# A change to a kernel

A Trainium2 kernel in raw Bass. Each change is traced through the code before it is run; then its result is given, and at the end why.

## The inputs

From the reference program:

~~~python
D_MODEL = 1024
BATCH = 1
SEQ = 256
DEPTH = 1
HEAD_DIM = 64
DIFF_WIDTH = D_MODEL // 2
DIFF_V_DIM = 2 * HEAD_DIM
N_DIFF_HEADS = DIFF_WIDTH // DIFF_V_DIM
MOBA_WIDTH = D_MODEL - DIFF_WIDTH
N_MOBA_HEADS = MOBA_WIDTH // HEAD_DIM
MIX_WIDTH = DIFF_WIDTH + MOBA_WIDTH
DQ_COLS = N_DIFF_HEADS * 2 * HEAD_DIM
DK_COLS = N_DIFF_HEADS * 2 * HEAD_DIM
DV_COLS = N_DIFF_HEADS * DIFF_V_DIM
MQ_COLS = N_MOBA_HEADS * HEAD_DIM
MK_COLS = N_MOBA_HEADS * HEAD_DIM
MV_COLS = N_MOBA_HEADS * HEAD_DIM
IN_WIDTH = DQ_COLS + DK_COLS + DV_COLS + MQ_COLS + MK_COLS + MV_COLS
Q_BLOCK = 128
MOBA_Q_BLOCK = 64
MOBA_BLOCK = 256
MOBA_TOPK = 3
N_BUCKETS = 32
MAX_DISTANCE = 128
N_BIAS_HEADS = N_DIFF_HEADS + N_MOBA_HEADS
N_GROUPS = 4
EXPERTS_PER_GROUP = 8
N_EXPERTS = N_GROUPS * EXPERTS_PER_GROUP
EXPERT_TOPK = 2
EXPERT_FF = D_MODEL // 2
EPS = 1e-6
NEG = -1e30
kernel_name = "hymba_diff_moba_hmoe_block"
_drawn_inputs = setup_inputs
def setup_inputs(seed: int = 0) -> dict:
    key = jax.random.key(seed)
    ks = jax.random.split(key, 24)
    f32 = jnp.float32
    nrm = lambda k, shape, s: jax.random.normal(k, shape, f32) * s
    gain = lambda k, shape: 1.0 + 0.05 * jax.random.normal(k, shape, f32)
    d = D_MODEL
    return {
        "x": nrm(ks[0], (BATCH, SEQ, d), 1.0),
        "c": nrm(ks[1], (BATCH, d), 1.0),
        "w_ada": nrm(ks[2], (DEPTH, d, 6 * d), 0.5 * d ** -0.5),
        "b_ada": nrm(ks[3], (DEPTH, 6 * d), 0.01),
        "pre_mix_gain": gain(ks[4], (DEPTH, d)),
        "post_mix_gain": gain(ks[5], (DEPTH, d)),
        "pre_ffn_gain": gain(ks[6], (DEPTH, d)),
        "post_ffn_gain": gain(ks[7], (DEPTH, d)),
        "w_in": nrm(ks[8], (DEPTH, d, IN_WIDTH), d ** -0.5),
        "lambda_q1": nrm(ks[9], (DEPTH, HEAD_DIM), 0.1),
        "lambda_k1": nrm(ks[10], (DEPTH, HEAD_DIM), 0.1),
        "lambda_q2": nrm(ks[11], (DEPTH, HEAD_DIM), 0.1),
        "lambda_k2": nrm(ks[12], (DEPTH, HEAD_DIM), 0.1),
        "diff_head_gain": gain(ks[13], (DEPTH, DIFF_V_DIM)),
        "w_out": nrm(ks[14], (DEPTH, MIX_WIDTH, d), MIX_WIDTH ** -0.5),
        "rel_bias": nrm(ks[15], (N_BUCKETS, N_BIAS_HEADS), 0.5),
        "w_group": nrm(ks[16], (DEPTH, d, N_GROUPS), d ** -0.5),
        "b_group": nrm(ks[17], (DEPTH, N_GROUPS), 0.01),
        "w_expert": nrm(ks[18], (DEPTH, d, N_EXPERTS), d ** -0.5),
        "b_expert": nrm(ks[19], (DEPTH, N_EXPERTS), 0.01),
        "w_gate": nrm(ks[20], (DEPTH, N_EXPERTS, d, EXPERT_FF), d ** -0.5),
        "w_up": nrm(ks[21], (DEPTH, N_EXPERTS, d, EXPERT_FF), d ** -0.5),
        "w_down": nrm(ks[22], (DEPTH, N_EXPERTS, EXPERT_FF, d), EXPERT_FF ** -0.5),
    }
def setup_inputs(seed=0):
    import zlib
    import numpy as np
    out = dict(_drawn_inputs(seed))
    spreads = {}
    factors = {'post_ffn_gain': 4.15,
     'lambda_q1': 8.0,
     'lambda_k1': 2.767,
     'b_group': 3.262,
     'b_expert': 2.959}
    for name, (base, spread) in spreads.items():
        noise = np.random.default_rng([zlib.crc32(name.encode()), seed]).standard_normal(out[name].shape)
        drawn = base * np.exp(spread * noise) if base else spread * noise
        out[name] = jnp.asarray(drawn.astype(out[name].dtype))
    for name, factor in factors.items():
        out[name] = (out[name] * factor).astype(out[name].dtype)
    return out
~~~

## The kernel

This version passes the check below. Parts that the changes do not touch are left out, as marked.

~~~python
import math
from contextlib import ExitStack
import concourse.bass as bass
from concourse import mybir
P = 128
SEQ, D = 256, 1024
TT = SEQ // P
DC = D // P
HEAD = 64
N_DIFF, N_MOBA = 4, 8
N_BIAS = N_DIFF + N_MOBA
PAIRS = N_DIFF + N_MOBA // 2
N_BUCKETS, MAX_DISTANCE = 32, 128
N_GROUPS, PER_GROUP = 4, 8
N_EXPERTS = N_GROUPS * PER_GROUP
FF = D // 2
# ... lines 17 to 19 left out
UW = 2048
RING = 12
AHEAD = 2
IN_FLIGHT = 3
HALF = 512
UPE = 6
UPT = 2 * UPE
SLOTS = 64
PASSES = SEQ // SLOTS
TURNS = N_EXPERTS // 2
LAST_TWO = TURNS // 2 - 1
ONEHOTS = 2 * TT + 1
HALVED = (3, 5)
# ... lines 33 to 39 stand in the diff
    units = halves[0] + halves[1]
    ada2 = [("ada", a, k) for a in (1, 2) for k in range(DC)]
    between = (3, 2, 3, 8)
    for b in range(2, 6):
# ... lines 44 to 47 left out
UNITS = prologue_units()
BASE = len(UNITS)
UNIT_AT = {u: n for n, u in enumerate(UNITS)}
ADA_ORDER = [u for u in UNITS if u[0] == "ada"]
def slot_of(n):
    return n % RING
def uses_of(n):
    return n // RING + 1
# ... lines 56 to 69 left out
def build(nc, x, c, w_ada, b_ada, pre_mix_gain, post_mix_gain, pre_ffn_gain, post_ffn_gain, w_in,
          lambda_q1, lambda_k1, lambda_q2, lambda_k2, diff_head_gain, w_out, rel_bias,
          w_group, b_group, w_expert, b_expert, w_gate, w_up, w_down, out):
    f32, f32r, bf16, i32 = mybir.dt.float32, mybir.dt.float32r, mybir.dt.bfloat16, mybir.dt.int32
    ALU, ACT, AX = mybir.AluOpType, mybir.ActivationFunctionType, mybir.AxisListType
    ctx = ExitStack()
    with ctx:
        def sb(name, shape, dt=f32, at=ctx):
# ... lines 78 to 84 stand in the diff
        ident = sb("ident", [P, P])
        ones = sb("ones", [P, P])
        ident16 = sb("ident16", [P, P], bf16)
        slot_no = sb("slot_no", [P, SLOTS])
# ... lines 89 to 93 left out
        st = sb("st", [P, 64])
        epsb = sb("epsb", [P, 1])
        hgain = sb("hgain", [P, 1])
        gain2 = sb("gain2", [P, DC])
        scol2 = sb("scol2", [P, DC])
        shcol2 = sb("shcol2", [P, DC])
        wr = sb("wr", [P, DC, N_GROUPS + N_EXPERTS])
# ... lines 101 to 119 left out
        S = sb("S", [P, 2, 2, 3 * P], at=early)
        PT = sb("PT", [P, 2, 3 * P], at=early)
        tabT = sb("tabT", [N_BIAS, N_BUCKETS], at=early)
        line = sb("line", [N_BIAS, 3 * P], at=early)
        gain = sb("gain", [P, 3, D], at=early)
        before = gain[:, 0, 0:P]
        upto = gain[:, 0, P:2 * P]
        qkT = sb("qkT", [P, 16, SEQ], at=early)
        MOD = sb("MOD", [P, 6 * D], at=early)
        hT = sb("hT", [P, DC, SEQ], at=early)
        cR, gainR = PT[0:DC, 1, 0:P], PT[0:DC, 1, P:2 * P]
        scaleR, shiftR = PT[0:DC, 1, 2 * P:3 * P], PT[0:DC, 0, 2 * P:3 * P]
# ... lines 132 to 144 stand in the diff
        GU = sb("GU", [P, 2 * FF])
        YH = sb("YH", [P, D], f32r)
        YL = sb("YL", [P, D], f32r)
        gcol = sb("gcol", [P, 2])
        zeros = SG[:].rearrange("p k s -> p (k s)")[:, 0:256]
        junk = W[0][:, 0:D]
        PS = ctx.enter_context(nc.psum_tensor("PS", [P, 8, 512], f32))
# ... lines 152 to 154 left out
        unit_in = [sem(f"unit_in{s}") for s in range(RING)]
        own_in = {v: sem(f"own_in{v}") for v in TWO_HOMES}
        ada_used, first_used, win_used = sem("ada_used"), sem("first_used"), sem("win_used")
        first_in = {n: sem(f"first_in{n}") for n, unit in enumerate(UNITS) if unit[0] == "first"}
# ... lines 159 to 165 left out
        router_in, hgain_in, line_out, toe_in = (sem(n) for n in ("router_in", "hgain_in", "line_out", "toe_in"))
# ... lines 167 to 175 left out
        out_mm, x2_ready, logit_mm, dve_step = (sem(n) for n in ("out_mm", "x2_ready", "logit_mm", "dve_step"))
# ... lines 177 to 187 left out
        zero_ready, high_ready, mid_ready, h3_ready = (
            sem(n) for n in ("zero_ready", "high_ready", "mid_ready", "h3_ready"))
        rest_ready = [sem(f"rest_ready{t}") for t in range(TT)]
        mod_strips, strips_out, mod_turned, col2_ready, wrs_ready, bias_mm, bias_ready = (
            sem(n) for n in ("mod_strips", "strips_out", "mod_turned", "col2_ready", "wrs_ready", "bias_mm", "bias_ready"))
        hT_low, gain2_in = sem("hT_low"), sem("gain2_in")
# ... lines 194 to 215 left out
        def most_tokens(eng):
            eng.wait_ge(placed, 1)
            return eng.value_load(maxcnt[0:1, 0:1], min_val=0, max_val=SEQ)
        def more_passes(eng, most, one_pass, p=1):
# ... lines 220 to 226 left out
        def turns_before(i, odd, p):
            return i * 2 + (odd + TURNS * p)
        def units_before(i, odd, p, u):
            return i * (2 * UPE) + (UPE * odd + u + TURNS * UPE * p)
        def turn_in_pass(i, odd):
            return odd if isinstance(i, int) and i == 0 else 2
        def is_last(i, odd):
            return isinstance(i, int) and i == LAST_TWO and odd == 1
        def unit_of(u, which):
            return 2 * u + which
        def in_own(odd, v, p):
            return p == 0 and v in (ODD_OWN if odd else EVEN_OWN)
        def home(odd, v, p):
# ... lines 240 to 253 stand in the diff
                    eng.wait_ge(half_in[u][which], 16 * (p + 1))
                elif q == (2 if u in HALVED else 0):
                    unit_arrived(eng, LAST_TWO, 1, unit_of(u, which), p)
        def both_used(eng, units):
            eng.wait_ge(unit_used[0], units)
            eng.wait_ge(unit_used[1], units)
# ... lines 260 to 269 stand in the diff
                k = source.shape[1]
                sp.dma_start(W[slot_of(n)][:].rearrange("p (k f) -> p k f", k=k), source).then_inc(unit_in[slot_of(n)], 16)
            def wait_reader(n):
                kind, a, b = UNITS[n]
                if kind == "first":
                    sp.wait_ge(first_used, FIRST_DONE[a, b])
                    if a == 1:
                        sp.wait_ge(scale_mm, b // 2 + 1)
                elif kind == "ada":
                    sp.wait_ge(ada_used, ADA_ORDER.index(UNITS[n]) + 1)
                elif kind == "win":
                    sp.wait_ge(win_used, 2 * (a + 1))
                else:
                    sp.wait_ge(wout_used if a > 1 else out_mm, 1 if a > 1 else TT)
            for n, (kind, a, b) in enumerate(UNITS):
                if n >= RING:
                    wait_reader(n - RING)
                    sp.wait_ge(unit_in[slot_of(n - IN_FLIGHT)], 16 * uses_of(n - IN_FLIGHT))
                elif n >= AHEAD:
                    sp.wait_ge(unit_in[n - AHEAD], 16)
                if kind == "first":
                    at = a * D + b // 2 * HALF
                    rows = w_ada[0].rearrange("(k p) n -> p k n", p=P)[:, 4 * (b % 2):4 * (b % 2) + 4, at:at + HALF]
                    for pair, landed in ((0, first_in[n]), (1, unit_in[n])):
                        sp.dma_start(W[n][:, 2 * pair * HALF:2 * (pair + 1) * HALF].rearrange("p (k f) -> p k f", k=2),
                                     rows[:, 2 * pair:2 * pair + 2, :]).then_inc(landed, 16)
                elif kind == "ada":
                    load(n, w_ada[0, b * P:(b + 1) * P, a * UW:(a + 1) * UW].rearrange("p (k f) -> p k f", k=1))
                elif kind == "win":
                    load(n, w_in[0].rearrange("(h k p) n -> h p k n", h=2, p=P)[b][:, :, a * 512:(a + 1) * 512])
                else:
# ... lines 301 to 312 stand in the diff
                    sp.wait_ge(mod_turned, 1)
                elif v == ODD_OWN[1]:
                    sp.wait_ge(x2_ready, 1 + TT)
                    sp.wait_ge(mod_mm, 2)
                else:
# ... lines 318 to 325 stand in the diff
                    halves = (slice(0, D), slice(D, 2 * D)) if u in HALVED else (slice(0, 2 * D),)
                    for cols in halves:
                        for which in (0, 1):
                            v = unit_of(u, which)
                            user = TURNS * (p + 1) - 1 - (2 if p == 0 and v in TWO_HOMES else 1)
                            sp.wait_ge(unit_used[which], UPE * user + u + 1)
# ... lines 332 to 338 stand in the diff
                    ready_at_first(v, 1)
                    fetch(v, 1, 2 + v % 2)
                for turn in range(1, RUN_AHEAD + 1):
                    for v in range(UPT):
                        load_unit(turn + 1 if v in TWO_HOMES else turn, v)
                for v in range(UPT):
                    if v not in TWO_HOMES:
                        load_unit(RUN_AHEAD + 1, v)
                for turn in range(RUN_AHEAD + 2, TURNS - 1):
                    for v in range(UPT):
                        load_unit(turn, v)
                last_turn(0)
            def more_pass(p):
                first = TURNS * UPE * p
                for v in range(UPT):
                    sp.wait_ge(unit_used[v % 2], first - UPE + v // 2 + 1)
                    fetch(v, 0, v % 2, p)
                with sp.Fori(1, TURNS - 1) as i:
                    for v in range(UPT):
                        sp.wait_ge(unit_used[v % 2], i * UPE + (first + v // 2 + 1 - UPE))
# ... lines 359 to 363 left out
            for part in range(2 * TT):
                t, cols = part // 2, slice(part % 2 * 512, part % 2 * 512 + 512)
                sp.wait_ge(final_row, part + 1)
                sp.dma_start(out_v[:, t, cols], Hn[:, t, cols]).then_inc(stored, 16)
            sp.wait_ge(stored, 16 * 2 * TT)
        @block.gpsimd
        def _(pool):
            def on_all(row, n):
                return bass.AP(row.tensor, row.offset, [[0, P], [1, n]])
            nc.gpsimd.memset(ones[:], 1.0).then_inc(pool_step, 1)
# ... lines 374 to 386 left out
            nc.gpsimd.memset(MOD[:, 2 * D:], 0.0).then_inc(rest_zero, 1)
# ... lines 388 to 391 left out
            for lo, hi, b in spread:
                nc.gpsimd.tensor_scalar(line[:, P - 1 + lo:P + hi], ones[0:N_BIAS, 0:1].to_broadcast([N_BIAS, hi - lo + 1]),
                                        tabT[:, b:b + 1], None, ALU.mult).then_inc(table_set, 1)
            pool.wait_ge(table_set, len(spread))
            pool.dma_start(line_dram, line[:]).then_inc(line_out, 16)
            pool.wait_ge(line_out, 16)
            pool.wait_ge(unit_in[slot_of(UNIT_AT["win", 2, 1])], 16 * uses_of(UNIT_AT["win", 2, 1]))
            pool.dma_start(toe[:], bass.AP(line_dram.tensor, 0, [[1, P], [3 * P, N_BIAS], [1, SEQ]])).then_inc(toe_in, 16)
# ... lines 400 to 412 stand in the diff
            nc.gpsimd.tensor_copy(ident16[:], ident[:]).then_inc(consts, 1)
            nc.gpsimd.tensor_copy(upto16[:], upto).then_inc(consts, 1)
            nc.gpsimd.tensor_copy(ones16[:], ones[:]).then_inc(consts, 1)
# ... lines 416 to 420 left out
            nc.gpsimd.tensor_tensor(diag, ident[:].rearrange("p (o q) -> p o q", o=1).to_broadcast([P, n, P]),
                                    st[:, 56:56 + n].rearrange("p (n o) -> p n o", o=1).to_broadcast([P, n, P]),
                                    ALU.mult).then_inc(diag_ready, 1)
            pool.wait_ge(gain_in, 32)
            pool.wait_ge(mod_row, 1)
            nc.gpsimd.tensor_tensor(MOD[:, 2 * D:3 * D], MOD[:, 2 * D:3 * D], gain[:, 1, :], ALU.mult).then_inc(gained, 1)
            pool.wait_ge(rms_mm, 2)
# ... lines 428 to 434 stand in the diff
                nc.gpsimd.tensor_copy(cur[:, buf, :, :], PG[:, bass.ds(turn * 2, 2), 0, :]).then_inc(cur_ready, 1)
            def prepare(turn, buf, m, n):
                pool.wait_ge(cur_ready, m)
                if not isinstance(n, int) or n:
                    pool.wait_ge(onehot_ready, n * ONEHOTS)
                if not (isinstance(turn, int) and turn == TURNS - 1):
                    column(turn + 1, 1 - buf)
# ... lines 442 to 445 left out
                nc.gpsimd.tensor_copy(cur16[:, buf, :, :, :], PG[:, bass.ds(turn * 2, 2), 1:4, :]).then_inc(onehot_ready, 1)
            def one_pass(p):
                at = TURNS * p
# ... lines 449 to 453 left out
                else:
                    pool.wait_ge(pass_shift, p)
                    pool.wait_ge(prep_mm, TURNS * p)
                    pool.wait_ge(cur_ready, at)
# ... lines 458 to 471 left out
        def _(act):
            def broadcast(row, n):
                return bass.AP(row.tensor, row.offset, [[0, P], [1, n]])
            with nc.allow_non_contiguous_dma(reason="small columns"):
                act.dma_start(cR, c.rearrange("b (k p) -> (b k) p", p=P)).then_inc(c_in, 16)
                act.dma_start(gainR, pre_mix_gain.rearrange("b (k p) -> (b k) p", p=P)).then_inc(pre_gain_in, 16)
                act.dma_start(scaleR, b_ada[:, D:2 * D].rearrange("b (k p) -> (b k) p", p=P)).then_inc(ada_b_in, 16)
                act.dma_start(shiftR, b_ada[:, 0:D].rearrange("b (k p) -> (b k) p", p=P)).then_inc(ada_b_in, 16)
                for t in range(TT):
                    act.dma_start(X[:, t, :], x[0, t * P:(t + 1) * P, :]).then_inc(x_in[t], 16)
# ... lines 482 to 485 left out
                act.dma_start(MOD[0:1, 2 * D:], b_ada[:, 2 * D:]).then_inc(ada_b_rest, 16)
                act.wait_ge(gain_mm, 1)
                nc.scalar.copy(gcols[:], PS[:, 1, 0:DC]).then_inc(gcol_ready, 1)
            def root_mean(n, source, squares):
                nc.scalar.activation(squares, source, ACT.Square, accum_out=st[:, n:n + 1]).then_inc(stat_sq, 1)
                act.wait_ge(stat_sq, n + 1)
                nc.scalar.activation(st[:, n:n + 1], st[:, n:n + 1], ACT.Sqrt, bias=epsb[:], scale=1.0 / D).then_inc(stat_std, 1)
            act.wait_ge(consts, 1)
            nc.scalar.activation(st[:, 14:15], epsb[:], ACT.Sqrt).then_inc(warm, 1)
# ... lines 495 to 497 left out
            for t in range(TT):
                act.wait_ge(stat_inv, t + 1)
                nc.scalar.mul(Hn[:, t, :], X[:, t, :], st[:, 48 + t:49 + t]).then_inc(h_ready, 1)
            act.wait_ge(xT_mm, 2 * TT)
            for half in range(2):
                act.wait_ge(scale_ready, half + 1)
                act.wait_ge(shift_mm, 2 * half + 1)
                nc.scalar.copy(shcol[:, 4 * half:4 * half + 2], PS[:, 3, 0:2]).then_inc(shift_ready, 1)
# ... lines 506 to 509 left out
            def projection(half):
# ... lines 511 to 513 left out
                if b in (2, 5):
                    nc.scalar.copy(Hn[:, h, (b // 3) * 512:(b // 3) * 512 + 512], bank).then_inc(proj_ready, 1)
# ... lines 516 to 520 left out
            def exps(g):
                act.wait_ge(negmax, 2 * (g + 1))
                for m in range(2):
                    for t, cols in ((0, slice(0, P)), (1, slice(P, 3 * P))):
                        col = 16 + 8 * (g % 2) + 2 * t + m
                        nc.scalar.activation(S[:, g % 2, m, cols], S[:, g % 2, m, cols], ACT.Exp,
                                             bias=st[:, col:col + 1],
                                             accum_out=st[:, col + 4:col + 5]).then_inc(exp_ready, 1)
            def transposed(g):
# ... lines 530 to 533 left out
                nc.scalar.copy(PT[:, 0:maps, :], PS[:, 4:4 + maps, 0:3 * P]).then_inc(pt_ready, 1)
            def outputs(g):
                act.wait_ge(pv_mm, g + 1)
                y = PS[:, value_bank(g), 0:SEQ]
                nc.scalar.copy(qkT[:, output_chunk(g), :], y).then_inc(y_ready, 1)
# ... lines 539 to 551 left out
            nc.scalar.activation(st[:, 10:12], st[:, 8:10], ACT.Exp).then_inc(lam_exp, 1)
# ... lines 553 to 568 left out
            nc.scalar.copy(MOD[:, 2 * D:3 * D], PS[:, 0:2, :].rearrange("p b f -> p (b f)")).then_inc(mod_row, 1)
# ... lines 570 to 572 left out
            transposed(7)
            outputs(6)
            act.wait_ge(sq_mm, 1)
            nc.scalar.activation(st[:, 56:64], PS[:, 7, 0:N_DIFF * TT], ACT.Sqrt, bias=epsb[:],
# ... lines 577 to 583 stand in the diff
                               PS[:, 4 + g, :].rearrange("p (k t) -> p k t", k=4)).then_inc(hT_ready, 1)
            def half_square(n, source, half):
                cols = slice(half * FF, half * FF + FF)
                nc.scalar.activation(sq[:, cols], source[:, cols], ACT.Square, accum_out=st[:, 16 + n:17 + n]).then_inc(stat_sq if half else y_sq, 1)
            def half_root(n, count):
                act.wait_ge(y_sum, count)
                nc.scalar.activation(st[:, n:n + 1], st[:, n:n + 1], ACT.Sqrt, bias=epsb[:], scale=1.0 / D).then_inc(stat_std, 1)
            act.wait_ge(out_mm, 1)
            root_mean(2, OUT[:, 0, :], sq)
            act.wait_ge(x2_ready, 1)
            root_mean(3, X[:, 0, :], sq)
            act.wait_ge(out_half, 1)
# ... lines 596 to 602 stand in the diff
            x2_transposed(0)
            x2_transposed(1)
            act.wait_ge(bias_mm, 1)
            nc.scalar.copy(bias[:], PS[:, 1, 0:36]).then_inc(bias_ready, 1)
            act.wait_ge(stat_sq, 5)
            act.wait_ge(x2_ready, 2)
            half_square(2, X[:, 1, :], 0)
            act.wait_ge(x2_ready, 3)
            half_square(3, X[:, 1, :], 1)
# ... lines 612 to 620 stand in the diff
            nc.scalar.copy(GU[:], PS[:, 2:4, :].rearrange("p b f -> p (b f)")).then_inc(mod_row, 1)
            act.wait_ge(pair_sub, 1)
            nc.scalar.activation(st[:, 44:46], st[:, 44:46], ACT.Exp).then_inc(pair_exp, 1)
            nc.scalar.activation(st[:, 15:16], epsb[:], ACT.Silu).then_inc(warm, 1)
            act.wait_ge(pos_mm, 1)
            def one_pass(p):
                if p:
                    act.wait_ge(scat_mm, TURNS * p)
                def output_high(buf, units):
                    both_used(act, units)
                    nc.scalar.mul(YH[:], PS[:, 2:4, :].rearrange("p b f -> p (b f)"),
                                  gcol[:, buf:buf + 1]).then_inc(yh_ready, 1)
                def tokens(n):
                    act.wait_ge(gather_mm, n * 2 + 1)
                    for k in range(4):
                        nc.scalar.activation(XT[:, k, :], PS[:, 2, k * P:(k + 1) * P], ACT.Identity,
                                             bias=shcol2[:, k:k + 1], scale=scol2[:, k:k + 1]).then_inc(xt_act, 1)
                def gate_half(n):
                    act.wait_ge(gained, 2)
                    both_used(act, n * UPE + 2)
                    nc.scalar.copy(GU[:, 0:FF], PS[:, 0, :]).then_inc(gu_half, 1)
                def up_half(n):
                    both_used(act, n * UPE + 4)
                    nc.scalar.copy(GU[:, FF:2 * FF], PS[:, 1, :]).then_inc(gu_read, 1)
                def last_output(half, units):
# ... lines 646 to 650 left out
                    nc.scalar.mul(YH[:, half * FF:(half + 1) * FF], PS[:, 2 + half, :], gcol[:, 1:2]).then_inc(yh_ready if half else yh_half, 1)
# ... lines 652 to 654 left out
                def slots(n, buf, used, bank=0):
# ... lines 656 to 658 left out
                    nc.scalar.copy(ST[:, buf, :], PS[:, bank, :].bitcast(bf16)[:, 0:SEQ]).then_inc(scatT_ready, 1)
                    for which in (0, 1):
                        rows = slice(which * SLOTS, (which + 1) * SLOTS)
                        nc.scalar.copy(gcol[rows, buf:buf + 1], PS[rows, bank, SEQ + which:SEQ + which + 1]).then_inc(scatT_ready, 1)
                def two(i):
                    for odd in (0, 1):
                        n = turns_before(i, odd, p)
                        turn = turn_in_pass(i, odd)
# ... lines 667 to 680 left out
                nc.scalar.activation(st[:, 14:15], epsb[:], ACT.Sqrt).then_inc(warm, 1)
# ... lines 682 to 688 left out
            act.wait_ge(scat_mm, TURNS)
# ... lines 690 to 693 left out
        def _(dve):
# ... lines 695 to 699 left out
            def ada(n):
                _, a, k = ADA_ORDER[n]
                at = UNIT_AT[ADA_ORDER[n]]
# ... lines 703 to 709 left out
            def first(part, k, half, begin=0, end=HALF):
                at = UNIT_AT["first", part, 2 * half + k // 4]
# ... lines 712 to 725 left out
            for half in range(2):
# ... lines 727 to 738 left out
                nc.vector.scalar_tensor_tensor(scol[:, four], PS[:, 2, 0:4], 1.0, gcols[:, four], ALU.add, ALU.mult).then_inc(scale_ready, 1)
# ... lines 740 to 746 left out
                for k in (4 * half + 2, 4 * half + 3):
                    nc.vector.tensor_scalar(hT[:, k, :], PS[:, 4 + k // 2, (k % 2) * SEQ:(k % 2 + 1) * SEQ],
                                            scol[:, k:k + 1], shcol[:, k:k + 1], ALU.mult, ALU.add).then_inc(hT_dve, 1)
# ... lines 750 to 754 left out
            nc.vector.tensor_reduce(st[:, 8:10], lams[:, 0:2, :], AX.X, ALU.add).then_inc(lam_sum, 1)
# ... lines 756 to 762 left out
            def scores(g):
# ... lines 764 to 767 left out
                for t, cols, j in ((0, slice(0, P), slice(P - 1, None, -1)), (1, slice(P, 3 * P), slice(2 * P - 1, None, -1))):
# ... lines 769 to 773 left out
                    nc.vector.tensor_tensor(S[:, g % 2, :, cols], PS[:, 2:4, cols], bias, ALU.add).then_inc(score_read, 1)
# ... lines 775 to 778 left out
            def probabilities(g):
# ... lines 780 to 786 left out
                for t, cols in ((0, slice(0, P)), (1, slice(P, 3 * P))):
# ... lines 788 to 797 left out
                    if g < N_DIFF:
                        nc.vector.tensor_tensor(S[:, g % 2, 0, cols], S[:, g % 2, 0, cols], S[:, g % 2, 1, cols],
                                                ALU.add).then_inc(prob_ready, 2)
# ... lines 801 to 809 left out
            nc.vector.reciprocal(st[:, 56:64], st[:, 56:64]).then_inc(inv_rms, 1)
            def scale_diff(half):
                dve.wait_ge(rms_mm, half + 1)
                yd = qkT[:, 2 * half:2 * half + 2, :].rearrange("p h t -> p (h t)")
                nc.vector.scalar_tensor_tensor(yd, yd, hgain[:], PS[:, 7, :], ALU.mult, ALU.mult).then_inc(ydiff_ready, 1)
# ... lines 815 to 827 stand in the diff
            dve.wait_ge(stat_sq, 3)
            link(nc.vector.tensor_tensor(Hn[:, 0, :], OUT[:, 0, :], MOD[:, 2 * D:3 * D], ALU.mult))
            inverse(2)
            dve.wait_ge(stat_inv, 3)
            nc.vector.scalar_tensor_tensor(X[:, 0, :], Hn[:, 0, :], st[:, 50:51], X[:, 0, :], ALU.mult, ALU.add).then_inc(x2_ready, 1)
            inverse(3)
            def row_half(half):
                return slice(half * FF, half * FF + FF)
            def row_sum(n):
# ... lines 837 to 839 left out
                nc.vector.tensor_tensor(st[:, n:n + 1], st[:, a:a + 1], st[:, a + 1:a + 2], ALU.add).then_inc(y_sum, 1)
            def scaled_out(half):
                dve.wait_ge(stat_sq if half else y_sq, 5 if half else 1)
                cols = row_half(half)
                return nc.vector.tensor_tensor(Hn[:, 1, cols], OUT[:, 1, cols], MOD[:, 2 * D + half * FF:2 * D + half * FF + FF], ALU.mult)
# ... lines 845 to 849 left out
            for half in range(2):
                cols = row_half(half)
                nc.vector.scalar_tensor_tensor(X[:, 1, cols], Hn[:, 1, cols], st[:, 52:53], X[:, 1, cols],
                                               ALU.mult, ALU.add).then_inc(x2_ready, 1)
            dve.wait_ge(hT_mm, 3)
# ... lines 855 to 866 stand in the diff
            g4 = lambda k: rt[:, k, :, 0:N_GROUPS]
            def spread(v, n):
                return v.rearrange("p (t o) -> p t o", o=1).to_broadcast([P, TT, n])
            def first_index(vals, most, k, n):
                b = rt[:, k, :, 0:n]
                for t in range(TT):
                    last = nc.vector.scalar_tensor_tensor(b[:, t, :], vals[:, t, :], most[:, t:t + 1], num32[:, t, 0:n], ALU.is_equal, ALU.mult)
                link(last)
                link(nc.vector.tensor_reduce(st[:, 46:48], b, AX.X, ALU.min))
# ... lines 876 to 888 left out
            nc.vector.tensor_tensor(g4(0), G, spread(gm, N_GROUPS), ALU.subtract).then_inc(group_sub, 1)
# ... lines 890 to 900 left out
            nc.vector.tensor_tensor(d, m2, m1, ALU.subtract).then_inc(pair_sub, 1)
            o2 = first_of(R[7], m2, 8, N_EXPERTS)
            nc.vector.tensor_tensor(m16[:], o1, o2, ALU.add).then_inc(routed, 1)
# ... lines 904 to 911 left out
            nc.vector.tensor_reduce(maxcnt[:], PS[0:1, 1, 64:64 + N_EXPERTS], AX.X, ALU.max).then_inc(placed, 1)
            def gate_parts():
# ... lines 914 to 924 left out
                for part in range(3):
# ... lines 926 to 929 left out
                    else:
                        nc.vector.tensor_copy(gates(part), R[3]).then_inc(gates_ready, 1)
            def one_pass(p):
                if p:
                    dve.wait_ge(scat_mm, TURNS * p)
                    dve.wait_ge(onehot_ready, ONEHOTS * TURNS * p)
                    nc.vector.tensor_scalar(PG[:, :, 0, :], PG[:, :, 0, :], -float(SLOTS), None, ALU.add).then_inc(pass_shift, 1)
                def output_low(buf, done):
                    dve.wait_ge(yh_ready, done)
                    nc.vector.scalar_tensor_tensor(YL[:], PS[:, 2:4, :].rearrange("p b f -> p (b f)"), gcol[:, buf:buf + 1],
                                                   YH[:].bitcast(f32), ALU.mult, ALU.subtract).then_inc(yl_ready, 1)
                def last_output(half, done):
                    cols = slice(half * FF, (half + 1) * FF)
# ... lines 943 to 960 left out
                def two(i):
                    for odd in (0, 1):
                        n = turns_before(i, odd, p)
                        turn = turn_in_pass(i, odd)
# ... lines 965 to 987 left out
            for t in range(TT):
                inverse(6 + t)
                dve.wait_ge(stat_inv, 7 + t)
                for half in range(2):
                    cols = slice(half * 512, half * 512 + 512)
# ... lines 993 to 995 left out
        def _(pe):
            def arrived(unit):
                at = UNIT_AT[unit]
# ... lines 999 to 1021 left out
            def scale_columns(half):
# ... lines 1023 to 1025 left out
                if half == 0:
                    pe.wait_ge(c_silu, 1)
                    for k in ON_TENSOR:
                        at = UNIT_AT["first", 1, k // 4]
# ... lines 1030 to 1037 left out
            def shift_columns(half):
                pe.wait_ge(scale_ready, half + 1)
                for chunk in range(2):
                    at = 4 * half + 2 * chunk
# ... lines 1042 to 1136 left out
            def weigh_values(g):
# ... lines 1138 to 1147 left out
                else:
                    jobs = []
                    for m in range(2):
                        c0 = 512 + (2 * (g - N_DIFF) + m) * HEAD
                        jobs.append((m, slice(64 * m, 64 * m + 64), Hn[:, 0, c0:c0 + HEAD], Hn[:, 1, c0:c0 + HEAD]))
                for m, rows, v0, v1 in jobs:
                    nc.tensor.matmul(PS[rows, bank, 0:SEQ], v0, PT[:, m, 0:SEQ], start=True, stop=False)
                    last = nc.tensor.matmul(PS[rows, bank, P:SEQ], v1, PT[:, m, SEQ:3 * P], start=False, stop=True)
                last.then_inc(pv_mm, 1)
            def sum_part(a, bank):
                pe.wait_ge(ada_used, DC * (a // 2))
                sum_rows(mod_parts(a), bank)
# ... lines 1160 to 1171 stand in the diff
                    pe.wait_ge(diag_ready, 1)
                else:
                    pe.wait_ge(ydiff_ready, half)
                nc.tensor.matmul(PS[:, 7, :], ones[:], diag[:, 4 * half:4 * half + 4, :].rearrange("p n q -> p (n q)"),
# ... lines 1176 to 1238 left out
            for half in range(2):
                for k in range(4):
                    arrived(("wout", k // 2, 0))
                    wo = W[slot_of(UNIT_AT["wout", k // 2, 0])][:, (k % 2) * D + half * 512:(k % 2) * D + half * 512 + 512]
                    last = nc.tensor.matmul(PS[:, 2 + half, :], qkT[:, output_chunk(k), P:2 * P], wo, start=False, stop=(k == 3))
                last.then_inc(out_mm if half else out_half, 1)
            def turn_over(n, bank):
                for i in range(n):
# ... lines 1247 to 1254 stand in the diff
                for k in range(DC):
                    last = nc.tensor.matmul(lg, hT[:, k, t * P:(t + 1) * P], wrs[:, k, :], start=(k == 0), stop=(k == DC - 1))
                return last
            pe.wait_ge(col2_ready, 2)
            pe.wait_ge(x2_ready, 1)
# ... lines 1260 to 1272 stand in the diff
            pe.wait_ge(hT_ready, 2)
            logits_of(0)
            pe.wait_ge(hT_low, 1)
            pe.wait_ge(hT_ready, 3)
            logits_of(1).then_inc(logit_mm, 1)
            pe.wait_ge(x2_ready, 3)
# ... lines 1279 to 1294 left out
            pe.wait_ge(h3_ready, TT)
            def one_pass(p):
                def gather(n, buf, turn):
                    if turn or p:
                        pe.wait_ge(onehot_ready, n * ONEHOTS + 2 * TT)
                    else:
                        pe.wait_ge(first_onehot, 1)
                    if turn == 1 and not p:
                        pe.wait_ge(scatT_ready, 3)
# ... lines 1304 to 1321 stand in the diff
                    turn_over_half(0, gate_turned)
                def transpose_up(n):
                    pe.wait_ge(gu_read, n + 1)
# ... lines 1325 to 1347 left out
                def gate_up(n, i, odd):
# ... lines 1349 to 1351 left out
                    for u in range(4):
# ... lines 1353 to 1358 left out
                        for q in range(4):
# ... lines 1360 to 1369 left out
                            for which in (0, 1):
                                rows = halves_of(which)
# ... lines 1372 to 1376 left out
                def down(n, i, odd):
                    pe.wait_ge(hid_ready, n + 1)
                    for u in (4, 5):
                        for which in (0, 1):
                            unit_arrived(pe, i, odd, unit_of(u, which), p)
                        for q in range(4):
                            k = 2 * (u - 4) + q // 2
                            for which in (0, 1):
                                rows = halves_of(which)
# ... lines 1386 to 1390 left out
                def last_down(n):
                    pe.wait_ge(hid_ready, n + 1)
                    for u in (4, 5):
                        for q in range(4):
                            halves_arrived(pe, u, q, p)
                            k = 2 * (u - 4) + q // 2
                            for which in (0, 1):
                                rows = halves_of(which)
# ... lines 1399 to 1417 left out
                def two(i):
                    for odd in (0, 1):
                        n = turns_before(i, odd, p)
                        turn = turn_in_pass(i, odd)
# ... lines 1422 to 1461 left out
~~~

## The check

Each version is built for the chip and then run in the instruction-level simulator with its race detector on. The run must end, and the outputs must be finite and agree with the reference within bounds. A version can fail by a data race, a semaphore race, a deadlock, NaN or inf, wrong values, a read of memory that it has not written, or a refusal by the build. The simulator fills memory that was never written with NaN and refuses most reads of bytes that still belong to an earlier tile.

## Change 1, to the kernel above

~~~diff
--- before.py
+++ after.py
@@ -33,7 +33,9 @@
 EVEN_OWN = (8, 9, 10, 11)
 ODD_OWN = (0, 1, 2)
 TWO_HOMES = ODD_OWN + EVEN_OWN
-RUN_AHEAD = 6
+RUN_AHEAD = 3
+TAIL_OF = {0: 2, 4: 6, 5: 7, 8: 10, 9: 11}
+JOINED = range(2, TURNS - 2)
 def prologue_units():
     halves = [[("first", part, 2 * half + j) for part in (1, 0) for j in range(2)]
               + [("win", b, half) for b in range(2)] for half in range(2)]
@@ -78,7 +80,13 @@
             return at.enter_context(nc.sbuf_tensor(name, shape, dt))
         def sem(name):
             return ctx.enter_context(nc.semaphore(name))
-        W = [sb(f"W{slot}", [P, UW]) for slot in range(RING)]
+        WP = {v: sb(f"WP{v}", [P, 2 * UW]) for v in TAIL_OF}
+        W = [None] * RING
+        for head, tail in TAIL_OF.items():
+            W[slot_of(BASE + head)] = WP[head][:, 0:UW]
+            W[slot_of(BASE + tail)] = WP[head][:, UW:2 * UW]
+        for v in (1, 3):
+            W[slot_of(BASE + v)] = sb(f"WS{v}", [P, UW])[:]
         X = sb("X", [P, TT, D])
         Hn = sb("Hn", [P, TT, D])
         G2 = sb("G2", [P, D])
@@ -132,13 +140,19 @@
         lams = PT[:, 0, 0:4 * HEAD].rearrange("p (n d) -> p n d", n=4)
         early.close()
         sq = MOD[:, 0:D]
-        modR = MOD[:, 0:HALF]
+        modR = MOD[0:64, 0:D]
         diag = MOD[:, D:2 * D].rearrange("p (n q) -> p n q", n=N_DIFF * TT)
-        V = [sb(f"V{n}", [P, UW]) for n in range(len(EVEN_OWN) + 1)]
+        VP = {v: sb(f"VP{v}", [P, 2 * UW]) for v in EVEN_OWN[0:2]}
+        V = [VP[v][:, 0:UW] for v in EVEN_OWN[0:2]] + [VP[v][:, UW:2 * UW] for v in EVEN_OWN[0:2]]
+        V += [sb("V4", [P, UW])[:]]
         H3 = sb("H3", [P, 3, TT, D], bf16)
         XT = sb("XT", [P, DC, 2 * SLOTS])
+        def in_rows(tile):
+            return tile.rearrange("p (d k) -> p d k", k=DC)
+        def part_rows(part, t):
+            return H3[:, part, t, :].rearrange("p (k d) -> p d k", k=DC)
         SG = sb("SG", [P, FC, 2 * SLOTS])
-        V += [sb("V5", [P, UW]), Hn[:].rearrange("p t d -> p (t d)")]
+        V += [sb("V5", [P, UW])[:], Hn[:].rearrange("p t d -> p (t d)")]
         HT = sb("HT", [P, FC, 2 * SLOTS])
         ST = sb("ST", [P, 2, SEQ], f32r)
         OH = sb("OH", [P, 2, TT, 2 * SLOTS], bf16)
@@ -240,14 +254,26 @@
             return V[(EVEN_OWN + ODD_OWN).index(v)] if in_own(odd, v, p) else W[slot_of(BASE + v)]
         def landing(odd, v, p):
             return own_in[v] if in_own(odd, v, p) else unit_in[slot_of(BASE + v)]
+        def joined(turn, v):
+            return turn in JOINED and any(v in pair for pair in TAIL_OF.items()) and not (turn % 2 and v in ODD_OWN)
+        def landings(turn, v):
+            tails = tuple(TAIL_OF.values())
+            return sum(in_own(t % 2, v, 0) == in_own(turn % 2, v, 0) and not (v in tails and joined(t, v))
+                       for t in range(turn + 1))
         def unit_arrived(eng, i, odd, v, p):
-            if in_own(odd, v, p):
-                eng.wait_ge(own_in[v], i * 16 + 16)
-            elif p == 0 and v in TWO_HOMES:
-                eng.wait_ge(unit_in[slot_of(BASE + v)], i * 16 + 16 * uses_of(BASE + v))
-            else:
-                fills = uses_of(BASE + v) + odd + TURNS * p - (TURNS // 2 if v in TWO_HOMES else 0)
-                eng.wait_ge(unit_in[slot_of(BASE + v)], i * 32 + 16 * fills)
+            if p:
+                first = uses_of(BASE + v) - 1 + max(landings(TURNS - 2 + t, v) for t in range(2) if not in_own(t, v, 0))
+                eng.wait_ge(unit_in[slot_of(BASE + v)], i * 32 + 16 * (first + TURNS * (p - 1) + odd + 1))
+                return
+            before = 0 if in_own(odd, v, 0) else uses_of(BASE + v) - 1
+            if isinstance(i, int):
+                eng.wait_ge(landing(odd, v, 0), 16 * (before + landings(2 * i + odd, v)))
+                return
+            if joined(2 + odd, v) and v not in TAIL_OF:
+                v -= 2
+                before = 0 if in_own(odd, v, 0) else uses_of(BASE + v) - 1
+            first, step = landings(2 + odd, v), landings(4 + odd, v) - landings(2 + odd, v)
+            eng.wait_ge(landing(odd, v, 0), i * (16 * step) + 16 * (before + first - step))
         def halves_arrived(eng, u, q, p):
             for which in (0, 1):
                 if q == 0 and u in HALVED:
@@ -260,10 +286,13 @@
         def unit_source(e, u):
             if u < 4:
                 w = (w_gate, w_up)[u // 2]
-                v = w.rearrange("l e (h p k) f -> h (l e) p (k f)", p=P, h=2)[u % 2]
+                v = w.rearrange("l e (p h k) f -> h (l e) p (k f)", p=P, h=2)[u % 2]
             else:
-                v = w_down.rearrange("l e (h p k) f -> h (l e) p (k f)", p=P, h=2)[u - 4]
+                v = w_down.rearrange("l e (p h k) f -> h (l e) p (k f)", p=P, h=2)[u - 4]
             return v[bass.ds(e, 1)].rearrange("a p f -> (a p) f")
+        def two_units_source(e, u):
+            w = (w_gate, w_up, w_down)[u // 2]
+            return w.rearrange("l e (p k) f -> (l e) p (k f)", p=P)[bass.ds(e, 1)].rearrange("a p f -> (a p) f")
         @block.sync
         def _(sp):
             def load(n, source):
@@ -301,12 +330,15 @@
                     load(n, w_out[0].rearrange("(h k p) n -> h p k n", h=4, p=P)[a])
             def fetch(v, odd, e, p=0):
                 sp.dma_start(home(odd, v, p)[:], unit_source(e, v // 2)).then_inc(landing(odd, v, p), 16)
+            def fetch_two(v, odd, e):
+                tile = VP[v] if in_own(odd, v, 0) else WP[v]
+                sp.dma_start(tile[:], two_units_source(e, v // 2)).then_inc(landing(odd, v, 0), 16)
             def ready_at_first(v, odd):
                 if not in_own(odd, v, 0):
                     wait_reader(BASE + v - RING)
                 elif not odd:
                     sp.wait_ge(pt_mm, PAIRS)
-                    if v > EVEN_OWN[1]:
+                    if v % 2:
                         sp.wait_ge(pv_mm, PAIRS)
                         sp.wait_ge(gained, 1)
                 elif v == ODD_OWN[0]:
@@ -318,8 +350,13 @@
                     sp.wait_ge(h3_ready, TT)
             def load_unit(turn, v):
                 user = turn - (2 if v in TWO_HOMES else 1)
+                if joined(turn, v) and v in TAIL_OF:
+                    return
                 sp.wait_ge(unit_used[v % 2], UPE * user + v // 2 + 1)
-                fetch(v, turn % 2, 2 * turn + v % 2)
+                if joined(turn, v):
+                    fetch_two(v - 2, turn % 2, 2 * turn + v % 2)
+                else:
+                    fetch(v, turn % 2, 2 * turn + v % 2)
             def last_turn(p):
                 e = N_EXPERTS - 2
                 for u in range(UPE):
@@ -332,7 +369,7 @@
                             sp.dma_start(home(1, v, p)[:, cols], unit_source(e + which, u)[:, cols]).then_inc(
                                 landing(1, v, p) if cols is halves[-1] else half_in[u][which], 16)
             def first_pass():
-                for v in range(UPT):
+                for v in (0, 1, 2, 3, 4, 5, 6, 7, 8, 10, 9, 11):
                     ready_at_first(v, 0)
                     fetch(v, 0, v % 2)
                 for v in EVEN_OWN + ODD_OWN:
@@ -400,13 +437,10 @@
             pool.wait_ge(unit_in[slot_of(UNIT_AT["win", 5, 1])], 16 * uses_of(UNIT_AT["win", 5, 1]))
             with nc.allow_non_contiguous_dma(reason="router columns"):
                 pool.dma_start(gain[:, 1, :], on_all(post_mix_gain, D)).then_inc(gain_in, 16)
-                pool.dma_start(gain2[:].rearrange("p (h q) -> p h q", h=2),
-                               pre_ffn_gain.rearrange("l (h p q) -> (l p) h q", p=P, h=2)).then_inc(gain2_in, 16)
+                pool.dma_start(gain2[:], pre_ffn_gain.rearrange("l (p k) -> (l p) k", p=P)).then_inc(gain2_in, 16)
                 pool.dma_start(G2[:], on_all(post_ffn_gain, D)).then_inc(gain_in, 16)
-                for h in range(2):
-                    for w, cols in ((w_group, slice(0, N_GROUPS)), (w_expert, slice(N_GROUPS, None))):
-                        pool.dma_start(wr[:, 4 * h:4 * h + 4, cols],
-                                       w[0].rearrange("(h p q) n -> h p q n", p=P, h=2)[h]).then_inc(router_in, 16)
+                for w, cols in ((w_group, slice(0, N_GROUPS)), (w_expert, slice(N_GROUPS, None))):
+                    pool.dma_start(wr[:, :, cols], w[0].rearrange("(p k) n -> p k n", p=P)).then_inc(router_in, 16)
                 pool.dma_start(brow[:, 0:N_GROUPS], b_group).then_inc(router_in, 16)
                 pool.dma_start(brow[:, N_GROUPS:], b_expert).then_inc(router_in, 16)
             pool.wait_ge(consts, 2)
@@ -428,7 +462,7 @@
             nc.gpsimd.memset(zeros, 0.0).then_inc(zero_ready, 1)
             for t in range(TT):
                 pool.wait_ge(mid_ready, t + 1)
-                nc.gpsimd.tensor_tensor(H3[:, 2, t, :], Hn[:, t, :], H3[:, 1, t, :], ALU.subtract).then_inc(h3_ready, 1)
+                nc.gpsimd.tensor_tensor(part_rows(2, t), in_rows(Hn[:, t, :]), part_rows(1, t), ALU.subtract).then_inc(h3_ready, 1)
             pool.wait_ge(mod_row, 2)
             nc.gpsimd.tensor_tensor(G2[:], G2[:], GU[:], ALU.mult).then_inc(gained, 1)
             def column(turn, buf):
@@ -577,7 +611,7 @@
                                  scale=1.0 / (2 * HEAD)).then_inc(rms_ready, 1)
             outputs(7)
             act.wait_ge(mod_strips, 4)
-            nc.scalar.copy(modR, PS[:, 4, :]).then_inc(strips_out, 1)
+            nc.scalar.copy(modR, PS[0:64, 4:6, :].rearrange("p b f -> p (b f)")).then_inc(strips_out, 1)
             def x2_transposed(g):
                 act.wait_ge(hT_mm, g + 1)
                 nc.scalar.copy(hT[:, 4 * (g % 2):4 * (g % 2) + 4, g // 2 * P:(g // 2 + 1) * P],
@@ -596,7 +630,7 @@
             act.wait_ge(stat_sq, 4)
             half_square(0, OUT[:, 1, :], 0)
             act.wait_ge(stat_inv, 4)
-            nc.scalar.mul(H3[:, 0, 0, :], X[:, 0, :], st[:, 51:52]).then_inc(high_ready, 1)
+            nc.scalar.mul(part_rows(0, 0), in_rows(X[:, 0, :]), st[:, 51:52]).then_inc(high_ready, 1)
             act.wait_ge(out_mm, 2)
             half_square(1, OUT[:, 1, :], 1)
             half_root(4, 1)
@@ -612,9 +646,9 @@
             x2_transposed(3)
             half_root(5, 2)
             act.wait_ge(rest_ready[0], 1)
-            nc.scalar.copy(H3[:, 1, 0, :], Hn[:, 0, :]).then_inc(mid_ready, 1)
+            nc.scalar.copy(part_rows(1, 0), in_rows(Hn[:, 0, :])).then_inc(mid_ready, 1)
             act.wait_ge(rest_ready[1], 1)
-            nc.scalar.copy(H3[:, 1, 1, :], Hn[:, 1, :]).then_inc(mid_ready, 1)
+            nc.scalar.copy(part_rows(1, 1), in_rows(Hn[:, 1, :])).then_inc(mid_ready, 1)
             act.wait_ge(group_sub, 1)
             nc.scalar.activation(rt[:, 0, :, 0:N_GROUPS], rt[:, 0, :, 0:N_GROUPS], ACT.Exp).then_inc(group_exp, 1)
             act.wait_ge(mod_mm, 2)
@@ -815,13 +849,13 @@
             scale_diff(0)
             dve.wait_ge(mod_turned, 1)
             dve.wait_ge(gain2_in, 16)
-            turned = PS[:, 4, :].rearrange("p (q a h o) -> p a h q o", q=4, a=2, h=2)
-            nc.vector.tensor_copy(shcol2[:].rearrange("p (h q) -> p h q", h=2), turned[:, 0, :, :, 0]).then_inc(col2_ready, 1)
-            nc.vector.scalar_tensor_tensor(scol2[:].rearrange("p (h q) -> p h q", h=2), turned[:, 1, :, :, 0], 1.0,
-                                           gain2[:].rearrange("p (h q) -> p h q", h=2), ALU.add, ALU.mult).then_inc(col2_ready, 1)
+            turned = PS[:, 4, :].rearrange("p (k a o) -> p a k o", k=DC, a=2)
+            nc.vector.tensor_copy(shcol2[:], turned[:, 0, :, 0]).then_inc(col2_ready, 1)
+            nc.vector.scalar_tensor_tensor(scol2[:], turned[:, 1, :, 0], 1.0,
+                                           gain2[:], ALU.add, ALU.mult).then_inc(col2_ready, 1)
             scale_diff(1)
             dve.wait_ge(col2_ready, 2)
-            dve.wait_ge(router_in, 96)
+            dve.wait_ge(router_in, 64)
             nc.vector.tensor_tensor(wrs, wr[:], scol2[:].rearrange("p (k o) -> p k o", o=1).to_broadcast([P, DC, N_GROUPS + N_EXPERTS]),
                                     ALU.mult).then_inc(wrs_ready, 1)
             dve.wait_ge(gained, 1)
@@ -855,12 +889,12 @@
             nc.vector.tensor_copy(hT[:, 0:4, P:2 * P], PS[:, 6, :].rearrange("p (k t) -> p k t", k=4)).then_inc(hT_low, 1)
             row_sum(5)
             dve.wait_ge(high_ready, 1)
-            nc.vector.scalar_tensor_tensor(Hn[:, 0, :], X[:, 0, :], st[:, 51:52], H3[:, 0, 0, :], ALU.mult, ALU.subtract).then_inc(rest_ready[0], 1)
+            nc.vector.scalar_tensor_tensor(in_rows(Hn[:, 0, :]), in_rows(X[:, 0, :]), st[:, 51:52], part_rows(0, 0), ALU.mult, ALU.subtract).then_inc(rest_ready[0], 1)
             inverse(5)
             dve.wait_ge(stat_inv, 6)
-            nc.vector.tensor_scalar(H3[:, 0, 1, :], X[:, 1, :], st[:, 53:54], None, ALU.mult).then_inc(high_ready, 1)
+            nc.vector.tensor_scalar(part_rows(0, 1), in_rows(X[:, 1, :]), st[:, 53:54], None, ALU.mult).then_inc(high_ready, 1)
             dve.wait_ge(high_ready, 2)
-            nc.vector.scalar_tensor_tensor(Hn[:, 1, :], X[:, 1, :], st[:, 53:54], H3[:, 0, 1, :], ALU.mult, ALU.subtract).then_inc(rest_ready[1], 1)
+            nc.vector.scalar_tensor_tensor(in_rows(Hn[:, 1, :]), in_rows(X[:, 1, :]), st[:, 53:54], part_rows(0, 1), ALU.mult, ALU.subtract).then_inc(rest_ready[1], 1)
             R = [rt[:, k, :, :] for k in range(10)]
             L = logits[:]
             G, E = L[:, :, 0:N_GROUPS], L[:, :, N_GROUPS:]
@@ -1160,12 +1194,13 @@
             def strips():
                 pe.wait_ge(ada_used, 2 * DC)
                 for n in range(4):
-                    nc.tensor.matmul(PS[32 * n:32 * n + 32, 4, :], ones[:, 0:32], MOD[:, 3 * D + n * HALF:3 * D + (n + 1) * HALF],
+                    rows = slice(n // 2 * 32, n // 2 * 32 + 32)
+                    nc.tensor.matmul(PS[rows, 4 + n % 2, :], ones[:, 0:32], MOD[:, 3 * D + n * HALF:3 * D + (n + 1) * HALF],
                                      start=True, stop=True).then_inc(mod_strips, 1)
             def turn_strips():
                 pe.wait_ge(strips_out, 1)
-                for q in range(4):
-                    last = nc.tensor.transpose(PS[:, 4, q * P:(q + 1) * P], modR[:, q:q + HALF - 3:4], ident[:])
+                for k in range(DC):
+                    last = nc.tensor.transpose(PS[:, 4, k * 64:(k + 1) * 64], modR[:, k:k + D - 7:8], ident[0:64, 0:64])
                 last.then_inc(mod_turned, 1)
             def spread_inverse(half):
                 if half == 0:
@@ -1247,8 +1282,8 @@
                     nc.tensor.matmul(PS[:, bank, 0:P], ident[:], ident[:], start=True, stop=True)
             def transpose_x2(g):
                 for k in range(4):
-                    at = g % 2 * FF + k
-                    last = nc.tensor.transpose(PS[:, 4 + g, k * P:(k + 1) * P], X[:, g // 2, at:at + FF - 3:4], ident[:])
+                    at = g % 2 * 4 + k
+                    last = nc.tensor.transpose(PS[:, 4 + g, k * P:(k + 1) * P], X[:, g // 2, at:at + D - 7:8], ident[:])
                 last.then_inc(hT_mm, 1)
             def logits_of(t):
                 lg = PS[:, 0, t * 36:(t + 1) * 36]
@@ -1260,13 +1295,13 @@
             transpose_x2(0)
             transpose_x2(1)
             pe.wait_ge(stat_sq, 3)
-            pe.wait_ge(router_in, 96)
+            pe.wait_ge(router_in, 64)
             for k in range(DC):
                 nc.tensor.matmul(PS[:, 1, 0:36], shcol2[:, k:k + 1].to_broadcast([P, P]), wr[:, k, :], start=(k == 0), stop=False)
             nc.tensor.matmul(PS[:, 1, 0:36], ones[0:1, :], brow[0:1, :], start=False, stop=True).then_inc(bias_mm, 1)
             turn_over(2, 0)
             for g in (2, 3):
-                pe.wait_ge(x2_ready, g)
+                pe.wait_ge(x2_ready, 3)
                 transpose_x2(g)
             turn_over(2, 0)
             pe.wait_ge(wrs_ready, 1)
@@ -1304,18 +1339,17 @@
                     if turn == 2 or p:
                         pe.wait_ge(yl_ready, n - 1)
                     for k in range(DC):
-                        first = k // 4 * FF + k % 4
                         for t in range(TT):
                             for part in range(3):
-                                last = nc.tensor.matmul(PS[:, 2 + k // 4, k % 4 * P:(k % 4 + 1) * P], H3[:, part, t, first:first + FF - 3:4],
+                                last = nc.tensor.matmul(PS[:, 2 + k // 4, k % 4 * P:(k % 4 + 1) * P], H3[:, part, t, k * P:(k + 1) * P],
                                                         OH[:, buf, t, :], start=(t == 0 and part == 0),
                                                         stop=(t == TT - 1 and part == 2))
                         if k % 4 == 3:
                             last.then_inc(gather_mm, 1)
                 def turn_over_half(up, done):
                     for k in range(FC):
-                        first = up * FF + k // 2 * 2 * P + k % 2
-                        last = nc.tensor.transpose(PS[:, up, k * P:(k + 1) * P], GU[:, first:first + 2 * P - 1:2], ident[:])
+                        first = up * FF + k
+                        last = nc.tensor.transpose(PS[:, up, k * P:(k + 1) * P], GU[:, first:first + FF - 3:4], ident[:])
                     last.then_inc(done, 1)
                 def transpose_gate(n):
                     pe.wait_ge(gu_half, n + 1)
~~~

### Trace

**Step 1. The hunks, in order.**
- Constants: `RUN_AHEAD` 6→3, `TAIL_OF`, `JOINED = range(2, TURNS - 2)`, which is turns 2..13.
- `W`: five double tiles `WP` and two single tiles.
- `modR` becomes `MOD[0:64, 0:D]`. `V` is rebuilt from `VP[8]`, `VP[9]`, `V4`. `in_rows` and `part_rows` are new.
- `joined`, `landings`, `unit_arrived`: new wait values on `own_in` and `unit_in`.
- `unit_source`, `two_units_source`: weight row order.
- `fetch_two`, `ready_at_first`, `load_unit`, first fetch order 8, 10, 9, 11.
- Pool: `gain2`, `wr` DMAs (`router_in`), `H3` part 2.
- Act: strip copy from banks 4 and 5, `H3` parts 0 and 1.
- DVE: `turned`, `router_in` 64, `H3` and its remainders.
- PE: strips, `turn_strips`, `transpose_x2`, `x2_ready` 3, `gather`, `turn_over_half`.

**Step 2. Tiles of the ring.** Heads 0,4,5,8,9, tails 2,6,7,10,11 and singles 1,3 cover all twelve residues, so no `None` remains. Bytes per partition: 5 × 16384 + 2 × 8192 = 98304, equal to 12 × 8192. For `V`, `(EVEN_OWN + ODD_OWN).index` gives 8→VP8 first half, 9→VP9 first, 10→VP8 second, 11→VP9 second, 0→V4, 1→V5, 2→Hn. The size is unchanged.

**Step 3. Are early bytes overwritten too soon?** Counting from the start of the reused space, units 8 and 10 now hold bytes 0..16383, and 9 and 11 hold 16384..32767. Formerly the first 16 KiB (units 8, 9) waited only for `pt_mm`, and the second (10, 11) also for `pv_mm` and `gained`. `if v % 2:` gives exactly 9 and 11 the stronger wait. The order 8, 10, 9, 11 matches it.

**Step 4. Weight rows against activations.** Gate and up rows are now 8p + 4h + k, so feature chunk k holds features 8p + k. `X[..., at:at + D - 7:8]` runs at..at+1016, 128 elements, and the stop is 1024 at `at` = 7. `part_rows` puts source 8d + k at k·128 + d, and `gather` reads `k * P:(k + 1) * P`. `gain2` and `wr` use `(p k)`. The three agree.
Down rows are 4p + 2h + k; `GU[first:first + FF - 3:4]` gives 4p + k, and `k = 2 * (u - 4) + q // 2` matches. A joined load of 4096 columns is unit h=0 followed by h=1, which are exactly the two halves of the tile.

**Step 5. Strips.** n=0,1 write rows 0..31 of banks 4,5 with the two halves of shift; n=2,3 write rows 32..63 with scale. Act copies 64 × 1024. Each transpose takes [64,128] with `ident[0:64, 0:64]`, giving [128,64] at column 64k. `turned` picks 64k + 32a, shift for a=0. All eight pieces fit the 512 columns.
The `start=True` matmuls in one bank touch different quadrants, so neither clears the other's bits; the Trainium skill states that a zero region is bank × written quadrants.

**Step 6. Is bank 5 free for the strips?** `transposed(7)` reads `PS[:, 4:4 + maps, ...]` in one instruction, so what frees bank 4 frees bank 5 if both maps are read. The calling place of `strips()` and `value_bank` are left out. Afterwards PE next writes bank 5 in `transpose_x2(1)`, behind `col2_ready`, which follows `mod_turned`, which follows `strips_out`.

**Step 7. `modR` now covers columns 512..1023 of `MOD`.** Does it hit a live user? `diag` starts at column D. `sq` is `MOD[:, 0:D]`, which already contains the new range. Its later write in `root_mean(2, ...)` waits `out_mm` 1, produced by PE after the strip transposes if those precede it in the queue; matmuls complete in program order. The act write waits `mod_strips` 4, behind PE's earlier reads.

**Step 8. `load_unit`, first trips.** Iteration 1 loads two-home units for turn 2 and the others for turn 1. v=0 returns; v=2 waits `unit_used[0]` ≥ 2 and fetches both for e=4. Since PE counts u in order, the tail's wait includes the head's. v=10 waits ≥ 6, all of turn 0, whose units are already issued. Iteration 2: v=6 joins turn 2 at ≥ 10, needing turn 1's units, loaded in iteration 1 or before it. After iteration 3, units 3..7 of turn 4 load, then whole turns 5..14. Turn t waits on turns t−1 or t−2 only, both issued, so no cycle forms. Turn 14 is not joined; its unit 10 waits for turn 12. Turn 15 comes from `last_turn`.

**Step 9. Arrival counts, loop trips.** i=1, even, v=2: `joined(2, 2)`, so v becomes 0; landings 2, step 1, value 16(before+2): turns 0 and 2 landed. Odd v=2 stays itself in `Hn`: 16·1 + 16 = 32, from turns 1 and 3. v=6 becomes 4: landings(2)=3, step 2, giving 16(before+3). v=10 odd becomes 8 in W: turns 1 and 3. Middle i=4, even v=10: `own_in[8]` needs 16·5, from turns 0,2,4,6,8. Correct.

**Step 10. Last turns and later passes.** Integer i=7: turn 14, v=10 counts turns 0 and 14, value 32, matching two separate DMAs. v=6 at turn 15 counts 0,1,14,15. Could an integer i fall in a joined turn, making a tail wait on its own semaphore? Turns 0, 1, 14, 15 lie outside `JOINED`; `turn_in_pass` and `is_last` show integers 0 and `LAST_TWO`, but the loop's own calls are left out, so another integer stays possible. For p=1, `first` takes landings 14 or 15 of the W home: v=10 gives two, matching turns 1 and 15, and `TURNS * (p - 1) + odd + 1` adds single fetches. No value mixes two DMAs in flight on one semaphore, because each load waits for the previous use.

**Step 11. Row waits.** `wr` now has 2 + 2 DMAs, 64, and both printed waits say 64; `gain2_in` is still 16. `transpose_x2(2)` now reads both halves of `X[:, 1, :]`, and `x2_ready` counts 1, 2, 3; the wait of 3 covers it. DVE produces 3 before it waits `hT_mm` 3, so there is no cycle.

**Step 12. `H3` operands.** Each part/row still occupies the same bytes; the permuted forms are three-dimensional with partition in dim 0. `mid_ready`, `high_ready` and `rest_ready` keep their order. Pool touches SBUF only.

**Step 13. Weighing.** No printed line yields a fault. The riskiest new access is PE reading a tail tile whose arrival is signalled on its head's semaphore; in the loop trips, where `i` is not an integer, `v -= 2` with the recomputed `before` closes it. The remaining doubts are bank 5 under the unseen call of `strips()` and the loop's left-out calls. The forecast is a pass.

Verdict before the run: it passes the check (chance of passing: 82 in 100).

### Result

The version passed the check. It also gave the right result on a Trainium2 chip.

## Why change 1 passed

A near version failed with a data race:

~~~text
RaceCondition: Single-core race (core 0)
READ(X) without proper synchronization with prior op WRITE(X) which is DVE instruction #165, but this READ is only synchronized with DVE instructions through #164.
Prior Instruction I-2709 : DVE TensorScalarPtr out=[dt.float32@X_set+1536:[[2048, 128], [1, 512]]] in=[dt.float32@Hn_set+1536:[[2048, 128], [1, 512]], dt.float32@st_set+52:[[64, 128], [1, 1]], dt.float32@X_set+1536:[[2048, 128], [1, 512]]] op0=AluOpType.mult reverse0=False op1=AluOpType.add reverse1=False apply_transpose=False is_tensor_scalar_addr=False is_scalar_tensor_tensor=True is_tensor_tensor_scan=False negate_second_output=False  update:S[x2_ready]++1
[cut]
~~~

From that version to this one:

~~~diff
--- before.py
+++ after.py
@@ -1302,5 +1302,5 @@
             turn_over(2, 0)
             for g in (2, 3):
-                pe.wait_ge(x2_ready, g)
+                pe.wait_ge(x2_ready, 3)
                 transpose_x2(g)
             turn_over(2, 0)
~~~

The easiest place to break is the transpose of the second token tile. Before the change, `at = g % 2 * FF + k` with `at:at + FF - 3:4` kept g = 2 within columns 0 to 511 of `X[:, 1, :]`, and `x2_ready` 2 marks that half written. The change reads `at:at + D - 7:8`: for g = 2, `at` is 0 to 3, so each transpose takes 64 of its 128 columns from 512 upwards. That half is written by the second trip of the DVE loop, whose increment brings `x2_ready` to 3. `pe.wait_ge(x2_ready, 3)` covers both trips.

The near version differs only in waiting for `g`, so g = 2 started at 2. Its message names a DVE write to `X_set+1536`, 512 wide: with 1024 columns per tile, that is tile 1, second half, carrying `update:S[x2_ready]++1`. It is instruction #165, while the read is synchronized only through #164. The reading instruction is cut from the message; it is likely the first transpose of `transpose_x2(2)`.

The deciding columns and counts come from the code. The Trainium skill's architecture page says that engines run in parallel and synchronize only through semaphores. This version also ran correctly on a chip; the near version on a chip is not run.

The trace in hindsight. The forecast was right. Step 11 decided the case: it saw that `transpose_x2(2)` now "reads both halves of `X[:, 1, :]`" and closed it with the wait of 3, which is what the near run tests. Recounted: `router_in` is four DMAs, 64; `JOINED` is turns 2 to 13; `own_in[8]` needs 80 at i = 4 for even unit 10. Step 13 called the tail tiles the riskiest access; the near run shows the `x2_ready` wait was a live risk as well. Step 3 assumed the allocation order. Steps 6, 7 and 10 rested in part on left-out lines: the call of `strips()`, the PE order before `out_mm`, and the loop calls. The race-checked pass settles those doubts for the simulated run.

To carry over. When a change turns a half-row read into a strided read across the whole row, check that the reader's wait counts the writer of every half now touched, not only the half that it read before.
